# Start-up of the fused GLA/HGRN2 layer: loading of the first weight pieces and the norm weight, RMS statistics of token tile 0, warm-up transposes, and the matching semaphore counts

A Trainium2 kernel in raw Bass, reviewed for correctness before it was run.

## The reference

~~~python
import jax, jax.numpy as jnp
from jax import lax
import numpy as np
D_MODEL = 2048
BATCH = 1
SEQ = 512
DEPTH = 1
D_INNER = D_MODEL
GLA_WIDTH = D_INNER // 2
GLA_HEADS = 4
GLA_HEAD_V = GLA_WIDTH // GLA_HEADS
GLA_HEAD_K = GLA_HEAD_V // 2
GLA_KEY_WIDTH = GLA_HEADS * GLA_HEAD_K
GLA_LOWRANK = 16
GLA_TAU = 16.0
HGRN_WIDTH = D_INNER - GLA_WIDTH
HGRN_EXPAND = 128
HGRN_HEADS = HGRN_WIDTH // HGRN_EXPAND
HGRN_HEAD_V = HGRN_WIDTH // HGRN_HEADS
CHUNK = 64
EPS = 1e-6
SPLIT_SIZES = (GLA_KEY_WIDTH, GLA_KEY_WIDTH, GLA_WIDTH, GLA_WIDTH, GLA_LOWRANK,
               HGRN_WIDTH, HGRN_WIDTH, HGRN_WIDTH, HGRN_WIDTH)
D_PROJ = sum(SPLIT_SIZES)
kernel_name = "hymba_gla_hgrn2_parallel_layer"
def rmsnorm(x, g):
    x32 = x.astype(jnp.float32)
    y = x32 * lax.rsqrt(jnp.mean(x32 * x32, axis=-1, keepdims=True) + EPS)
    return (y * g.astype(jnp.float32)).astype(x.dtype)
def head_rmsnorm(o, g):
    B, T, H, dv = o.shape
    o32 = o.astype(jnp.float32)
    y = o32 * lax.rsqrt(jnp.mean(o32 * o32, axis=-1, keepdims=True) + EPS)
    return y.reshape(B, T, H * dv) * g.astype(jnp.float32)
def split_heads(a, n_heads):
    B, T, D = a.shape
    return a.reshape(B, T, n_heads, D // n_heads)
def chunked_gated_linear_attention(q, k, v, log_g, scale):
    B, T, H, dk = q.shape
    dv = v.shape[-1]
    n_chunks = T // CHUNK
    def to_chunks(a):
        a = a.astype(jnp.float32)
        return a.reshape(B, n_chunks, CHUNK, H, a.shape[-1]).transpose(1, 0, 3, 2, 4)
    qc = to_chunks(q) * scale
    kc, vc, gc = to_chunks(k), to_chunks(v), to_chunks(log_g)
    causal = jnp.tril(jnp.ones((CHUNK, CHUNK), dtype=bool))[:, :, None]
    def step(S, inp):
        q_, k_, v_, g_ = inp
        b = jnp.cumsum(g_, axis=-2)
        diff = b[..., :, None, :] - b[..., None, :, :]
        decay = jnp.exp(jnp.where(causal, diff, -jnp.inf))
        A = jnp.einsum('bhid,bhjd,bhijd->bhij', q_, k_, decay)
        o_intra = jnp.einsum('bhij,bhje->bhie', A, v_)
        o_inter = jnp.einsum('bhid,bhde->bhie', q_ * jnp.exp(b), S)
        b_last = b[..., -1:, :]
        k_dec = k_ * jnp.exp(b_last - b)
        S_new = jnp.exp(b_last)[..., 0, :, None] * S + jnp.einsum('bhjd,bhje->bhde', k_dec, v_)
        return S_new, o_intra + o_inter
    S0 = jnp.zeros((B, H, dk, dv), jnp.float32)
    _, out = lax.scan(step, S0, (qc, kc, vc, gc))
    return out.transpose(1, 0, 3, 2, 4).reshape(B, T, H, dv)
def setup_inputs(seed: int = 0) -> dict:
    key = jax.random.key(seed)
    ks = jax.random.split(key, 12)
    f32 = jnp.float32
    x = jax.random.normal(ks[0], (BATCH, SEQ, D_MODEL), f32)
    norm_w = 1.0 + 0.02 * jax.random.normal(ks[1], (DEPTH, D_MODEL), f32)
    w_in = jax.random.normal(ks[2], (DEPTH, D_MODEL, D_PROJ), f32) * D_MODEL ** -0.5
    gla_w_up = jax.random.normal(ks[3], (DEPTH, GLA_LOWRANK, GLA_KEY_WIDTH), f32) * GLA_LOWRANK ** -0.5
    gla_b_up = 0.1 * jax.random.normal(ks[4], (DEPTH, GLA_KEY_WIDTH), f32)
    gla_norm_w = 1.0 + 0.02 * jax.random.normal(ks[5], (DEPTH, GLA_WIDTH), f32)
    hgrn_lb_logits = 0.5 * jax.random.normal(ks[6], (DEPTH + 1, HGRN_WIDTH), f32)
    hgrn_norm_w = 1.0 + 0.02 * jax.random.normal(ks[7], (DEPTH, HGRN_WIDTH), f32)
    w_out = jax.random.normal(ks[8], (DEPTH, D_INNER, D_MODEL), f32) * D_INNER ** -0.5
    final_norm_w = 1.0 + 0.02 * jax.random.normal(ks[9], (D_MODEL,), f32)
    return {"x": x, "norm_w": norm_w, "w_in": w_in, "gla_w_up": gla_w_up,
            "gla_b_up": gla_b_up, "gla_norm_w": gla_norm_w,
            "hgrn_lb_logits": hgrn_lb_logits, "hgrn_norm_w": hgrn_norm_w,
            "w_out": w_out, "final_norm_w": final_norm_w}
def reference(x, norm_w, w_in, gla_w_up, gla_b_up, gla_norm_w, hgrn_lb_logits,
              hgrn_norm_w, w_out, final_norm_w):
    offsets = [int(o) for o in np.cumsum(SPLIT_SIZES)[:-1]]
    lb_all = jnp.cumsum(jax.nn.softmax(hgrn_lb_logits.astype(jnp.float32), axis=0), axis=0)
    for l in range(DEPTH):
        h = rmsnorm(x, norm_w[l])
        proj = h @ w_in[l]
        gq, gk, gv, gg, glr, hq, hf, hi, hg = jnp.split(proj, offsets, axis=-1)
        log_a = jax.nn.log_sigmoid((glr @ gla_w_up[l] + gla_b_up[l]).astype(jnp.float32)) / GLA_TAU
        o_a = chunked_gated_linear_attention(
            split_heads(gq, GLA_HEADS), split_heads(gk, GLA_HEADS),
            split_heads(gv, GLA_HEADS), split_heads(log_a, GLA_HEADS),
            GLA_HEAD_K ** -0.5)
        o_a = head_rmsnorm(o_a, gla_norm_w[l]) * jax.nn.silu(gg.astype(jnp.float32))
        lb = lb_all[l]
        f = lb + (1.0 - lb) * jax.nn.sigmoid(hf.astype(jnp.float32))
        o_b = chunked_gated_linear_attention(
            split_heads(hq, HGRN_HEADS), split_heads(1.0 - f, HGRN_HEADS),
            split_heads(hi, HGRN_HEADS), split_heads(jnp.log(f), HGRN_HEADS),
            HGRN_EXPAND ** -0.5)
        o_b = head_rmsnorm(o_b, hgrn_norm_w[l]) * jax.nn.silu(hg.astype(jnp.float32))
        mixed = jnp.concatenate([o_a, o_b], axis=-1).astype(x.dtype)
        x = x + mixed @ w_out[l]
    return rmsnorm(x, final_norm_w)
_drawn_inputs = setup_inputs
def setup_inputs(seed=0):
    import zlib
    import numpy as np
    out = dict(_drawn_inputs(seed))
    spreads = {}
    factors = {'gla_b_up': 3.589, 'gla_norm_w': 7.445, 'hgrn_norm_w': 7.912, 'final_norm_w': 2.786}
    for name, (base, spread) in spreads.items():
        noise = np.random.default_rng([zlib.crc32(name.encode()), seed]).standard_normal(out[name].shape)
        drawn = base * np.exp(spread * noise) if base else spread * noise
        out[name] = __import__('jax').numpy.asarray(drawn.astype(out[name].dtype))
    for name, factor in factors.items():
        out[name] = (out[name] * factor).astype(out[name].dtype)
    return out
~~~

## The kernel before

This version passed the check below.

Parts that the change does not touch are left out, as marked.

~~~python
from contextlib import ExitStack
import concourse.bass as bass
from concourse import mybir
ALU = mybir.AluOpType
ACT = mybir.ActivationFunctionType
F32 = mybir.dt.float32
F32R = mybir.dt.float32r
U8 = mybir.dt.uint8
P = 128
T = 512
D = 2048
NT = T // P
KT = D // P
GLA_H, HG_H = 4, 8
LOWRANK = 16
TAU = 16.0
EPS = 1e-6
SCALE = float(P) ** -0.5
GW = 512
PK = 2
NP = KT // PK
RAW, SPL = 2, 4
LEAD = 3
C_GQ, C_GK, C_GV, C_GG = 0, 512, 1024, 2048
C_LR = 3072
C_HQ, C_HF, C_HI, C_HG = 3088, 4112, 5136, 6160
G_V, G_A, G_C, G_E, G_F, G_END = 0, 2, 4, 8, 12, 16
HP = NP // 2
LNEXP = "natural_log_exp_and_others"
QUAD = 4
LV = {3: 16, 4: 32, 5: 64}
NL, PACKED = 5, 4
NEXP, NARG = 9, 7
N_EXP, N_ARG = {3: 7, 4: 8, 5: 9}, {3: 5, 4: 6, 5: 7}
R_LOG, R_BUP, R_GNW, R_HNW, R_END = 0, 16, 20, 28, 36
NB, BW = 4, P // 4
LATER = [(0, 3 * QUAD), (6 * QUAD, 2 * QUAD), (10 * QUAD, QUAD)]
QW = P * 3 // 2
KL = [0, 1, 1, 2, 1]
T_HQ, T_HF, T_GA = 8, 16, 20
LN_SHIFT = 2
D_SUMS = {"S1": ("A21", "A22"), "S2": ("S1", "A11"), "S3": ("A11", "A21"), "S4": ("S2", "A12")}
D_PRODUCTS = [("W", "A12", "B21"), ("X", "A11", "B11"), ("Y", "S1", "X1"), ("X", "S2", "X2"), ("Z", "A22", "X4"),
              ("X", "S3", "X3"), ("W", "S4", "B22")]
D_ADDS = (3, 5)
D_N, ND = G_C * NP, 4 * len(D_PRODUCTS)
def first_piece(G):
    return G * NP if isinstance(G, int) and G < G_C else G * NP + ND
F_N = first_piece(G_F)
HT = T // 2
OPERANDS = [("S1", 0), ("A11", 0), ("S3", 0), ("S2", 0), ("A11", 1), ("S3", 1), ("A12", 0), ("A22", 0), ("S4", 0),
            ("A12", 1), ("S1", 1), ("S2", 1), ("A22", 1), ("S4", 1)]
SUMS = [("S3", 0), ("S1", 0), ("S2", 0), ("S3", 1), ("S4", 0), ("S1", 1), ("S2", 1), ("S4", 1)]
PRODUCTS = [("Z", "A11"), ("W", "A12"), ("X", "A11"), ("Y", "S1"), ("X", "S2"), ("W", "A22"), ("Y", "S4"), ("X", "S3"),
            ("Z", "S2"), ("Y", "S1"), ("Z", "S3"), ("W", "A22"), ("Y", "S4"), ("X", "A12")]
ADDS_ON = (4, 6, 7, 8, 10, 12)
TAKEN_FIRST = {4: 2, 5: 1, 6: 3, 7: 4, 8: 0, 9: 6, 10: 8, 11: 5, 12: 9, 13: 7}
BLOCKS = {"B11": (0, 0), "B12": (0, 1), "B21": (1, 0), "B22": (1, 1)}
COPIED = [("X1", "B11"), ("X3", "B12"), ("X2", "B22"), ("X4", "B21")]
ADDED = [("X1", "B12"), ("X3", "B22"), ("X2", "X1"), ("X4", "X2")]
XS = [name for name, _ in COPIED]
WEIGHTS = [(1, "B11"), (0, "B21"), (0, "B11"), (0, "X1"), (0, "X2"), (0, "X4"), (0, "B22"), (0, "X3"),
           (1, "X2"), (1, "X1"), (1, "X3"), (1, "X4"), (1, "B22"), (1, "B21")]
N_SUMS = 2 * NP
TAKES = [[(0, 2, 1)], [(0, 0, 1)], [(0, 0, 1)], [(1, 1, 1)], [(0, 1, -1)], [(1, 0, 1)], [(0, 1, 1)],
         [(1, 0, 1), (1, 1, -1)], [(0, 3, -1)], [(1, 3, 1)], [(1, 2, 1), (1, 3, -1)], [(1, 2, 1)], [(0, 3, 1)],
         [(0, 2, 1)]]
NPROD = len(PRODUCTS)
QP = 4
NF = NPROD * QP
G_MIN = -50.0
LB_MIN = 2.0 ** -60
EXL = {3: 0, 4: 1, 5: 0}
# ... lines 74 to 82 left out
def hymba_kernel(nc, x, norm_w, w_in, gla_w_up, gla_b_up, gla_norm_w, lb_logits, hgrn_norm_w, w_out,
                 final_norm_w, out):
    with ExitStack() as ctx:
        place = {}
        def sb(name, shape, dt=F32):
            place[name] = -(-nc.sbuf_base // 32) * 32
            return ctx.enter_context(nc.sbuf_tensor(name, shape, dt))
        def ps(name):
            return ctx.enter_context(nc.psum_tensor(name, [P, 512], F32))
        def sem(name):
            return ctx.enter_context(nc.semaphore(name))
# ... lines 94 to 138 left out
        w_sum = nc.dram_tensor("w_sum", (3, len(XS), QP, P, PK, GW), F32, kind="Internal").ap()
        vd = nc.dram_tensor("vd", (16, P, NT, P), F32, kind="Internal").ap()
# ... lines 141 to 151 left out
        po = ps("po")
        st = ps("st")
        side = [sc[0], sc[1], po, st]
        xin = feat[:, 0:16, :].rearrange("p (t a) n -> p t (a n)", t=NT)
        nwb = feat[:, 16:20, :].rearrange("p a n -> p (a n)")
        nrow = val[0:1, 0:2, :].rearrange("p a n -> p (a n)")
        ones = kd[:, 0:P]
        sq_hi = lrw.rearrange("p k r -> p (k r)")
        junk = feat[:, 20:24, :].rearrange("p a n -> p (a n)")
        lr_raw = bcum[:, 0:KT * LOWRANK].rearrange("p (k r) -> p k r", k=KT)
        wup = ex[1]
        lr3 = sq_lo
        wup3 = sq_hi
# ... lines 165 to 237 left out
        z_ps, z_abs = sem("z_ps"), sem("z_abs")
        hi_ok, lo_ok, piece_done = sem("hi_ok"), sem("lo_ok"), sem("piece_done")
        full = sem("full")
        free = [sem(f"free{c}") for c in range(4)]
        g_ok = sem("g_ok")
        gate_ok = sem("gate_ok")
        nb_ps, nb_ok, nb_ok_act, y_sq = sem("nb_ps"), sem("nb_ok"), sem("nb_ok_act"), sem("y_sq")
        arg_ok, exp_ok, kd_ok = sem("arg_ok"), sem("exp_ok"), sem("kd_ok")
        kT_ps, kT_ok = sem("kT_ps"), sem("kT_ok")
        lvl_ok, sc_ps, sc_ok = sem("lvl_ok"), sem("sc_ps"), sem("sc_ok")
        u_ps, s_ok, o_ps = sem("u_ps"), sem("s_ok"), sem("o_ps")
        sq_ok, ms_ps, rstd_ok = sem("sq_ok"), sem("ms_ps"), sem("rstd_ok")
        sq_cut, o_ok = sem("sq_cut"), sem("o_ok")
# ... lines 251 to 265 left out
        def wait_bank(eng, G, c):
            if c < 3:
                eng.wait_ge(full, G * 3 + (c + 1))
            else:
                eng.wait_ge(piece_done, first_piece(G) + NP)
        def queries(l):
            return ql[0 if l in (0, PACKED) else 1]
        def values_in(at):
            return v_in if at["nx"] == 2 else vh_in
        GLA_AT = [dict(H=0, X=0), dict(H=1, X=2), dict(H=2, X=4), dict(H=4, X=7)]
        HG_AT = [dict(H=3, X=6), dict(H=5, X=9)]
# ... lines 277 to 286 left out
        def _(sp):
            def group(src, col, G, pieces=range(NP)):
                for p in pieces:
                    n = first_piece(G) + p
                    s = p % RAW
                    last = QP if isinstance(G, int) and G == G_C and p < RAW else RAW
                    if not (isinstance(n, int) and n < RAW):
                        sp.wait_ge(lo_ok, n - last + 1)
                    rows = src[p * PK * P:(p + 1) * PK * P, bass.ds(col, GW)]
                    sp.dma_start(raw[:, s, :, :], rows.rearrange("(k p) n -> p k n", p=P)).then_inc(raw_in[s], 16)
            sp.dma_start(nrow, norm_w.rearrange("(o n) -> o n", o=1)).then_inc(nw_in, 16)
            def x_tile(t):
                sp.dma_start(xin[:, t, :], x[t * P:(t + 1) * P, :]).then_inc(x_in[t], 16)
            x_tile(0)
            group(w_in, C_GV, G_V, range(0, 2))
            x_tile(1)
            group(w_in, C_GV, G_V, range(2, 4))
            x_tile(2)
            x_tile(3)
            group(w_in, C_GV, G_V, range(4, NP))
            group(w_in, C_GV + GW, G_V + 1)
            group(w_in, C_GQ, G_A)
            group(w_in, C_GK, G_A + 1)
            for d in range(ND):
                idx, q = d // QP, d % QP
                name = D_PRODUCTS[idx][2]
                if idx == 0:
                    sp.wait_ge(lo_ok, D_N + d - RAW + 1)
                    sp.dma_start(raw[:, q % RAW, :, :], weight_piece(2, name, q)).then_inc(raw_in[q % RAW], 16)
                    continue
                if idx > 1:
                    sp.wait_ge(lo_ok, D_N + d - QP + 1)
                elif q < RAW:
                    sp.wait_ge(lo_ok, D_N + q + RAW + 1)
                if name in XS and q == 0:
                    sp.wait_ge(w_added[2 * len(XS) + XS.index(name)], 16 * QP)
                sp.dma_start(wslot(q), weight_piece(2, name, q)).then_inc(chain_in[q], 16)
            for i in range(2):
                group(w_in, i * GW + C_HQ, i * 2 + G_C)
# ... lines 326 to 328 left out
            with sp.Fori(0, 2) as i:
                group(w_in, i * GW + C_HG, i + (G_E + 2))
            sp.wait_ge(norm_ok, 16)
            for t in range(2):
                sp.dma_start(y[t], x[t * P:(t + 1) * P, :]).then_inc(x2_in[t], 16)
            for f in range(NF):
                idx, q = f // QP, f % QP
                if idx == 0:
                    sp.wait_ge(lo_ok, F_N + f - RAW + 1)
                    sp.dma_start(raw[:, q % RAW, :, :], weight_piece(*WEIGHTS[0], q)).then_inc(raw_in[q % RAW], 16)
                    continue
                if idx == 1 and q < RAW:
                    sp.wait_ge(lo_ok, F_N + q + RAW + 1)
                elif idx == 1:
                    sp.wait_ge(op_lo, op_count("S4", 0))
                else:
                    sp.wait_ge(lo_ok, F_N + f - QP + 1)
                pair, name = WEIGHTS[idx]
                if name in XS and q == 0:
                    sp.wait_ge(w_added[pair * len(XS) + XS.index(name)], 16 * QP)
                sp.dma_start(wslot(q), weight_piece(pair, name, q)).then_inc(chain_in[q], 16)
                if f in (13, 15):
                    t = f // 2 - 4
                    sp.wait_ge(op_lo, op_count("S4", 1))
                    sp.dma_start(y[t], x[t * P:(t + 1) * P, :]).then_inc(x2_in[t], 16)
                if f == 22:
                    sp.dma_start(fnb, final_norm_w.partition_broadcast(P)).then_inc(fn_in, 16)
            for j, t in enumerate((2, 3, 0, 1)):
                sp.wait_ge(yn, j + 1)
                sp.dma_start(out[t * P:(t + 1) * P, D // 2:], y[t][:, D // 2:]).then_inc(out_done, 16)
                sp.wait_ge(y_left, j + 1)
                sp.dma_start(out[t * P:(t + 1) * P, 0:D // 2], y[t][:, 0:D // 2]).then_inc(out_done, 16)
            sp.wait_ge(out_done, 2 * 16 * NT)
        @block.gpsimd
        def _(pool):
# ... lines 364 to 423 left out
        def _(pe):
# ... lines 425 to 452 left out
            def by_tile(G, pieces, before=lambda p, c: None, after=lambda p, c: None):
                for c in range(4):
                    for p in pieces:
                        if c == 0:
                            pe.wait_ge(lo_ok, G * NP + (p + 1))
                        before(p, c)
                        products(p, c, True)
# ... lines 460 to 530 left out
                    todo.setdefault(at["U"][xx], []).append(update(xx))
                    todo.setdefault(at["O"][xx], []).append(outputs(xx))
                todo.setdefault(at["M"], []).append(meansq)
                return todo
            pe.wait_ge(ones_ok, 1)
            pe.wait_ge(nw_in, 16)
            for j in range(4):
                pe.matmul(main[j][:, :], ones[0:1, :], nrow[:, j * 512:(j + 1) * 512], start=True,
                          stop=True).then_inc(nb_ps, 1)
            pe.wait_ge(consts, 1)
            def transposes(t, half):
                pe.wait_ge(xn_ok, 2 * t + half + 1)
                for j in (2 * half, 2 * half + 1):
                    if t:
                        pe.wait_ge(xt_lo, 4 * (t - 1) + j + 1)
                    for k in range(4 * j, 4 * j + 4):
                        mm = pe.transpose(side[j][:, (k % 4) * P:(k % 4 + 1) * P], xin[:, t, k * P:(k + 1) * P],
                                          ident[:, :])
                    mm.then_inc(xt_ps, 1)
            def before(p, c):
                if p == 0 and c % 2 == 0:
                    pe.wait_ge([nb_ok, nb_ok_act][c // 2], 2)
                if p % 2 == 0:
                    pe.wait_ge(xt_lo, 4 * c + p // 2 + 1)
            def after(p, c):
                if c == 0:
                    if p == 1:
                        transposes(0, 1)
# ... lines 559 to 561 left out
                        transposes(1, 1)
                elif p == 1 and c < 3:
                    for half in range(2):
                        transposes(c + 1, half)
            def filler(n):
                for _ in range(n):
                    pe.transpose(main[1][:, 0:P], ident[:, :], ident[:, :])
            def low_rank():
                pe.wait_ge(lrw_ok, 1)
                for k in range(KT):
                    pe.matmul(st[0:2 * LOWRANK, :], lrw[:, k, :], h_hi[:, k, :], start=(k == 0), stop=False)
                    mm = pe.matmul(st[0:2 * LOWRANK, :], lrw[:, k, :], h_lo[:, k, :], start=False, stop=(k == KT - 1))
                mm.then_inc(lr_ps, 1)
            def parameters():
                pe.wait_ge(par_in, 64)
                pe.transpose(po[:, 0:R_END], prow[0:R_END, 0:P], ident[0:R_END, 0:R_END]).then_inc(par_ps, 1)
            def decay_inputs():
                pe.wait_ge(lr_ok, 1)
                for h, bank in enumerate(side):
                    pe.matmul(bank[:, :], wup3[0:6 * LOWRANK, h * P:(h + 1) * P], lr3[0:6 * LOWRANK, :],
                              start=True, stop=True).then_inc(z_ps, 1)
            pe.wait_ge(nb_ok, 2)
            filler(4)
            transposes(0, 0)
            filler(8)
            by_tile(0, range(HP), before, after)
            pe.wait_ge(xt_lo, KT)
            group(0, True, {31: [parameters]}, range(HP, NP))
            group(1, True, {8: [low_rank], 16: [decay_inputs]})
# ... lines 591 to 607 left out
            for idx, (_, name, _) in enumerate(D_PRODUCTS):
# ... lines 609 to 613 left out
                for q in range(QP):
                    if name[0] == "S":
                        pe.wait_ge(d_low, d_sum(name) + q + 1)
                    pe.wait_ge(lo_ok, D_N + idx * QP + q + 1)
                    d_piece(idx, q)
            pe.wait_ge(d_out, 3)
# ... lines 620 to 629 left out
            def hg_pair(m):
                todo = {}
                for u in range(2):
                    z = 16 * u
                    todo |= head_tasks(hg_at(m, u) | dict(T=z, L=[z + 4, z + 4, z + 4, z + 8, z + 8], U=[z + 3],
                                                          O=[z + 11], M=z + 15 - u))
# ... lines 636 to 639 left out
            group(G_E + 3, False)
            def out_piece(idx, q, halves=(0, 1), cols=slice(0, GW), other=None):
                bank, name = PRODUCTS[idx]
                for kk in range(PK):
# ... lines 644 to 653 left out
            for idx in range(NPROD):
                name = PRODUCTS[idx][1]
                if idx in (2, 3):
                    for c in (2 * idx - 4, 2 * idx - 3):
                        pe.wait_ge(free[c], G_F)
                if idx in TAKEN_FIRST:
                    pe.wait_ge(taken, TAKEN_FIRST[idx] + 1)
                for q in range(QP):
                    if q % 2 == 0:
                        pe.wait_ge(op_lo, op_count(name, q // 2))
                    pe.wait_ge(lo_ok, F_N + idx * QP + q + 1)
                    if idx < NPROD - 1:
                        out_piece(idx, q).then_inc(piece_done, 1)
# ... lines 667 to 675 left out
        def _(act):
            step = Steps(act, a_step)
            def split(G, p):
                q = p + LEAD
                if isinstance(G, int) and G * NP + q >= G_END * NP:
                    return
                extra = (first_piece(G) - G * NP if isinstance(G, int) else ND) and QP // RAW * 16
                act.wait_ge(raw_in[q % RAW], G * (NP // RAW * 16) + extra + 16 * (q // RAW + 1))
                if not (isinstance(G, int) and G * NP + q < SPL):
                    act.wait_ge(piece_done, first_piece(G) + (q - SPL + 1))
                act.activation(w_hi[:, q % SPL, :, :], raw[:, q % RAW, :, :], ACT.Copy).then_inc(hi_ok, 1)
            def group(G, tasks, take, first=0):
                for p in range(NP):
                    if p >= first:
                        split(G, p)
                    for f in tasks.get(p, ()):
                        f()
# ... lines 693 to 697 left out
            def head(at, q_tile):
                H, X, nx, slot, n = at["H"], at["X"], at["nx"], at["slot"], at["n"]
                def e(n_arg, dst, src, scale=1.0):
                    act.wait_ge(arg_ok, H * NARG + n_arg)
                    act.activation(dst, src, ACT.Exp, scale=scale).then_inc(exp_ok, 1)
                def decay():
                    r = feat[:, n + T_HF, :]
                    act.activation(gdec[:, :], r, ACT.Ln, bias=lb[:, bass.ds(n, 1)],
                                   scale=oml[:, bass.ds(n, 1)]).then_inc(g_ok, 1)
                    act.activation(r, r, ACT.Identity, bias=oml[:, bass.ds(n, 1)],
                                   scale=noml[:, bass.ds(n, 1)]).then_inc(k_ok, 1)
                def values():
                    for xx in range(nx):
                        to = vst[xx] if nx == 2 else vst_h[slot]
                        act.dma_start(to[:, :, :], vd[bass.ds(at["R"] + xx, 1), :, :, :].rearrange(
                            "o p c n -> p (o c) n")).then_inc(values_in(at)[xx if nx == 2 else slot], 16)
                def early():
                    e(2, ex[2][:, 0:3 * P], ex[2][:, 0:3 * P])
                    e(2, ex[3][:, 0:3 * P], bcum[:, P:T])
# ... lines 717 to 725 left out
                def keys():
                    act.wait_ge(kT_ps, H + 1)
                    act.activation(kdT[:, :], st[:, 0:3 * P], ACT.Copy).then_inc(kT_ok, 1)
                def take(xx):
                    def f():
                        act.wait_ge(o_ps, X + (xx + 1))
                        act.activation(feat[:, q_tile + xx, :], po[:, :], ACT.Copy)
                        if nx == 2 and xx == 0:
                            act.activation(sq_first[:, :], po[:, :], ACT.Square).then_inc(po_read, 1)
                            return
                        if nx == 1:
                            act.activation(sq_hi, po[:, :], ACT.Square).then_inc(o_ok, 1)
                            act.wait_ge(o_ok, H + 1)
                        act.activation(po[:, :], po[:, :], ACT.Square).then_inc(sq_ok, 1)
                        if nx == 2:
                            act.wait_ge(sq_sum, n + 1)
                            act.activation(sq_hi, po[:, :], ACT.Copy).then_inc(o_ok, 1)
                    return f
                def rstd():
                    act.wait_ge(ms_ps, H + 1)
                    act.activation(po[:, :], po[:, :], ACT.Ln, bias=cst[:, 0:1],
                                   scale=2.0 ** -LN_SHIFT / (P * nx)).then_inc(ln_ok, 1)
                    act.wait_ge(ln_ok, H + 1)
                    act.activation(po[:, :], po[:, :], ACT.Exp, bias=cst[:, 1:2], scale=-0.5).then_inc(rstd_ok, 1)
                return dict(decay=decay, early=early, values=values, level=level, quads=quads, keys=keys, take=take, rstd=rstd)
            act.preload_act_table_set("sqrt_and_others")
            act.wait_ge(cst_ok, 1)
            def broadcast(j):
                act.wait_ge(nb_ps, j + 1)
                act.activation(nwb[:, j * 512:(j + 1) * 512], main[j][:, :], ACT.Copy).then_inc(nb_ok_act, 1)
            def squares(t):
                act.wait_ge(x_in[t], 16)
                step(act.activation(junk, xin[:, t, :], ACT.Square, accum_out=rs[:, t:t + 1]))
                step(act.activation(rs[:, t:t + 1], rs[:, t:t + 1], ACT.Sqrt, bias=cst[:, 2:3], scale=1.0 / D))
                act.sem_inc(xss, 1)
            def highs(t, js=range(4)):
                for j in js:
                    act.wait_ge(xt_ps, 4 * t + j + 1)
                    act.activation(h_hi[:, 4 * j:4 * j + 4, t * P:(t + 1) * P],
                                   side[j][:, :].rearrange("p (a n) -> p a n", a=4), ACT.Copy).then_inc(xt_hi, 1)
            squares(0)
            split(0, -3)
            broadcast(2)
            highs(0, [0])
            broadcast(3)
            split(0, -2)
            highs(0, [1])
            squares(1)
            split(0, -1)
            highs(0, [2, 3])
            split(0, 0)
# ... lines 777 to 797 left out
            def low_rank():
# ... lines 799 to 803 left out
                act.activation(wup3[n:2 * n, :], wup[0:n, :], ACT.Copy)
                act.activation(wup3[0:n, :], wup[0:n, :], ACT.Copy).then_inc(lr_hi, 1)
            def decays():
                for h, bank in enumerate(side):
# ... lines 808 to 814 left out
                    act.sem_inc(z_abs, 1)
            def store(tile, scale=1.0, func=ACT.Copy):
                def f(c):
                    act.activation(feat[:, tile(c), :], main[c][:, :], func, scale=scale).then_inc(free[c], 1)
                return f
            def values_out(half, c):
                def f():
                    act.wait_ge(free[c], G_V + half + 1)
                    act.dma_start(vd[4 * half:4 * half + 4, :, c, :].rearrange("x p n -> p x n"),
                                  val[:, c, half * GW:(half + 1) * GW].rearrange("p (x n) -> p x n", x=4)).then_inc(
                        v_out, 16)
                return f
# ... lines 827 to 829 left out
            def sum_high(name, n):
                def f():
                    if name == "S3" and n == 0:
                        act.wait_ge(v_out, 128)
                    act.wait_ge(d_summed, d_sum(name) + n + 1)
                    act.activation(d_operand(name, n)[0], d_v[n % 2], ACT.Copy).then_inc(d_high, 1)
                return f
            built = [(name, n) for name in ("S1", "S2", "S3") for n in range(4)]
            group(G_A, {p: [values_out(1, c) for c in range(4) if c == p - 1] + [sum_high(*b) for b in built[:p][-1:]]
                        for p in range(NP)}, store(lambda c: 2 * c, SCALE))
            group(G_A + 1, {p: [sum_high(*built[7 + p])] for p in range(5)}, store(lambda c: 2 * c + 1))
            def hi_tiles(need, slot, half, tile):
                def f():
                    act.wait_ge(d_out, need)
# ... lines 844 to 847 left out
            def copies(pieces, slot, bank):
                def f():
                    act.wait_ge(piece_done, D_N + pieces)
                    for a in range(2):
                        mm = act.activation(feat[:, slot + a, :], d_banks[bank][a][:, :], ACT.Copy)
# ... lines 853 to 857 left out
            todo |= {4: [copies(4, 12, "W")], 12: [copies(12, 14, "Y")],
                     23: [lambda: act.wait_ge(d_low, 16), copies(20, 16, "Y"), copies(20, 18, "Z")], 10: [hi_tiles(1, 12, 0, 0)], 26: [hi_tiles(3, 16, 1, 2), hi_tiles(3, 18, 0, 2)]}
            for d in range(LEAD, ND + LEAD):
                if d < ND:
                    idx, q = d // QP, d % QP
                    if idx == 0:
                        act.wait_ge(raw_in[q % RAW], 16 * (D_N // RAW + q // RAW + 1))
                    else:
                        act.wait_ge(chain_in[q], 16 * idx)
                    act.wait_ge(piece_done, D_N + d - SPL + 1)
                    act.activation(w_hi[:, q, :, :], raw[:, q % RAW, :, :] if idx == 0 else wslot(q),
                                   ACT.Copy).then_inc(hi_ok, 1)
                else:
                    split(G_C, d - ND - LEAD)
# ... lines 872 to 895 left out
            todo = gla_steps(0)
            todo[0] = [lambda: act.wait_ge(piece_done, D_N + ND), lambda: act.wait_ge(v_out, 128), gla_head(0)["values"]]
            todo[1] = [hi_tiles(4, 14, 1, 0)] + todo[1]
            group(G_C, todo, store(lambda c: T_HQ + c, SCALE))
# ... lines 900 to 917 left out
            def silu(c):
                act.activation(main[c][:, :], main[c][:, :], ACT.Silu).then_inc(gate_ok, 1)
            with act.Fori(0, 2) as i:
                group(i + G_E, hg_pair(i * 2 + 2), silu)
            group(G_E + 2, hg_pair(6, False), silu)
            def high(name, b):
                def f():
# ... lines 925 to 929 left out
                    value, hi, _ = operand(name, b)
                    act.activation(hi, value, ACT.Copy).then_inc(op_hi, 1)
                return f
            group(G_E + 3, {1: [high("S1", 0)], 2: [high("A11", 0), high("S3", 0)], 3: [high("S2", 0)],
                            4: [high("A11", 1), high("S3", 1)], 6: [high("A12", 0), high("A22", 0)],
                            7: [high("S4", 0)]}, silu)
            def out_split(f):
                if f >= NF:
                    return
                idx, q = f // QP, f % QP
                if idx == 0:
                    act.wait_ge(raw_in[q % RAW], 16 * (G_F * NP // RAW + QP // RAW + q // RAW + 1))
                else:
                    act.wait_ge(chain_in[q], 16 * (len(D_PRODUCTS) - 1 + idx))
                act.wait_ge(piece_done, F_N + f - SPL + 1)
                src = raw[:, q % RAW, :, :] if idx == 0 else wslot(q)
                act.activation(w_hi[:, q, :, :], src, ACT.Copy).then_inc(hi_ok, 1)
            def out_squares(t, cols, j, need):
                def f():
                    act.wait_ge(taken, need + 1)
# ... lines 950 to 978 left out
            def scaled(t, j):
                def f():
                    act.wait_ge(y_fn, j + 1)
                    act.activation(y[t][:, p0], y[t][:, p0], ACT.Copy,
                                   scale=rs[:, 4 * t + 2:4 * t + 3]).then_inc(y_left, 1)
                return f
            todo = {0: [high("A12", 1)], 1: [high("S1", 1)], 2: [high("S2", 1)], 3: [high("A22", 1)],
# ... lines 986 to 1003 left out
        def _(dve):
            step = Steps(dve, v_step)
            def split(G, p):
                q = p + LEAD
                if isinstance(G, int) and G * NP + q >= G_END * NP:
                    return
                dve.wait_ge(hi_ok, first_piece(G) + (q + 1))
                dve.tensor_tensor(w_lo[:, q % SPL, :, :], raw[:, q % RAW, :, :], w_hi[:, q % SPL, :, :],
                                  ALU.subtract).then_inc(lo_ok, 1)
            def group(G, tasks, take, first=0):
                for p in range(NP):
                    if p >= first:
                        split(G, p)
                    for f in tasks.get(p, ()):
                        f()
                for c in range(4):
                    wait_bank(dve, G, c)
                    take(c)
                for f in tasks.get("end", ()):
                    f()
            def head(at, q_tile, k_tile, g_tile):
                H, X, nx, slot, n = at["H"], at["X"], at["nx"], at["slot"], at["n"]
                quads_in = at["quads_in"]
                q, k = feat[:, q_tile, :], feat[:, k_tile, :]
                def halves(ap, s):
# ... lines 1029 to 1053 left out
                def arg(l):
# ... lines 1055 to 1060 left out
                    dve.tensor_tensor(eq, bq, ref, ALU.subtract).then_inc(arg_ok, 1)
                def scale(l):
                    s = LV[l]
                    dve.wait_ge(exp_ok, H * NEXP + N_EXP[l])
# ... lines 1065 to 1068 left out
                    if l == 3:
                        dve.tensor_tensor(keys, kh, ek, ALU.mult)
                        dve.tensor_tensor(queries(l)[:, 0:T // 2].rearrange("p (b s) -> p b s", s=s), qh, eq,
                                          ALU.mult).then_inc(lvl_ok, 1)
                        return
                    def half(ap):
                        v = ap.rearrange("p (c h n) -> p c h n", h=2, n=P // 2)[:, :, l - PACKED, :]
                        return v.rearrange("p c (b s) -> p c b s", s=s)
# ... lines 1077 to 1119 left out
                def args():
                    if nx == 1:
                        dve.wait_ge(g_ok, n + 1)
                    dve.tensor_tensor_scan(bcum[:, :], reset[:, :], gdec[:, :] if nx == 1 else feat[:, g_tile, :],
                                           0.0, ALU.mult, ALU.add).then_inc(arg_ok, 1)
                def ends():
                    dve.wait_ge(arg_ok, H * NARG + 1)
# ... lines 1127 to 1132 left out
                    dve.scalar_tensor_tensor(out=ex[0][:, :].rearrange("p (b r) -> p b r", r=4),
                                             in0=mid.rearrange("p (b o) -> p b o", o=1).to_broadcast([P, P, 4]),
                                             scalar=-0.5, in1=b4, op0=ALU.mult, op1=ALU.add).then_inc(arg_ok, 1)
                def early():
                    if nx == 1:
                        dve.wait_ge(k_ok, n + 1)
                    dve.wait_ge(exp_ok, H * NEXP + 1)
                    dve.wait_ge(arg_ok, H * NARG + 3)
                    dve.tensor_tensor(kd[:, :], k[:, 0:3 * P], ex[2][:, 0:3 * P], ALU.mult).then_inc(kd_ok, 1)
                    dve.wait_ge(exp_ok, H * NEXP + 2)
                    dve.tensor_tensor(qe[slot][:, :], q[:, P:T], ex[3][:, 0:3 * P], ALU.mult)
# ... lines 1144 to 1147 left out
                    dve.wait_ge(exp_ok, H * NEXP + 4)
                    dve.tensor_tensor(ql[0][:, :], q, ex[0][:, :], ALU.mult).then_inc(lvl_ok, 1)
                    arg(3)
                def states(xx):
                    def f():
                        dve.wait_ge(u_ps, X + (xx + 1))
                        dve.tensor_copy(state[:, 0:P], st[:, 0:P]).then_inc(s_step, 1)
                        for c in (1, 2):
                            dve.wait_ge(s_step, (X + xx) * 2 + c)
                            dve.scalar_tensor_tensor(out=state[:, c * P:(c + 1) * P], in0=state[:, (c - 1) * P:c * P],
                                                     scalar=dec[:, slot, c - 1:c], in1=st[:, c * P:(c + 1) * P],
                                                     op0=ALU.mult, op1=ALU.add).then_inc(s_step if c == 1 else s_ok, 1)
                    return f
                def cut():
# ... lines 1162 to 1167 left out
                def norm():
                    dve.wait_ge(rstd_ok, H + 1)
                    for xx in range(nx):
                        o = feat[:, q_tile + xx, :]
                        dve.scalar_tensor_tensor(out=o, in0=o, scalar=par[:, bass.ds(at["R"] + (R_GNW + xx), 1)],
                                                 in1=po[:, :], op0=ALU.mult, op1=ALU.mult).then_inc(norm_ok, 1)
                def of(f):
                    return lambda l: lambda: f(l)
                return dict(quads=quad_scale, args=args, ends=ends, early=early, norm=norm, states=states, cut=cut, arg=of(arg),
                            scale=of(scale), scores=of(scores))
            for j, v in enumerate((EPS * 2.0 ** -LN_SHIFT, -0.5 * LN_SHIFT * LN2, EPS, 1.0)):
                step(dve.memset(cst[:, j:j + 1], v))
            dve.sem_inc(cst_ok, 1)
            dve.wait_ge(ones_ok, 1)
            dve.tensor_copy(ones_r[:, :], ones).then_inc(onesr_ok, 1)
            def normalise(t, half):
                h = slice(half * D // 2, (half + 1) * D // 2)
                if half == 0:
                    dve.wait_ge(xss, t + 1)
                    step(dve.reciprocal(rs[:, t:t + 1], rs[:, t:t + 1]))
                dve.scalar_tensor_tensor(out=xin[:, t, h], in0=xin[:, t, h], scalar=rs[:, t:t + 1], in1=nwb[:, h],
                                         op0=ALU.mult, op1=ALU.mult).then_inc(xn_ok, 1)
            def lows(t, js=range(4)):
                for j in js:
                    dve.wait_ge(xt_hi, 4 * t + j + 1)
                    h = (slice(None), slice(4 * j, 4 * j + 4), slice(t * P, (t + 1) * P))
                    dve.tensor_tensor(h_lo[h], side[j][:, :].rearrange("p (a n) -> p a n", a=4), h_hi[h],
                                      ALU.subtract).then_inc(xt_lo, 1)
            for j in range(2):
                dve.wait_ge(nb_ps, j + 1)
                dve.tensor_copy(nwb[:, j * 512:(j + 1) * 512], main[j][:, :]).then_inc(nb_ok, 1)
            dve.wait_ge(nb_ok, 2)
            normalise(0, 0)
            split(0, -3)
            lows(0, [0])
            split(0, -2)
            dve.wait_ge(nb_ok_act, 2)
            normalise(0, 1)
            lows(0, [1])
            normalise(1, 0)
            split(0, -1)
            lows(0, [2])
            split(0, 0)
# ... lines 1211 to 1219 left out
            step(dve.tensor_tensor(lrw[:, :, LOWRANK:], lr_raw, lrw[:, :, 0:LOWRANK], ALU.subtract))
            dve.sem_inc(lrw_ok, 1)
            def values(half):
                def f(c):
                    dve.tensor_copy(val[:, c, bass.ds(half * GW, GW)], main[c][:, :]).then_inc(free[c], 1)
                return f
            group(0, {}, values(0), 1)
            dve.wait_ge(par_ps, 1)
            step(dve.tensor_copy(par[:, :], po[:, 0:R_END]))
            l0, l1 = par[:, 0:HG_H], par[:, HG_H:2 * HG_H]
            step(dve.tensor_tensor(lb[:, :], l0, l1, ALU.max))
            step(dve.tensor_tensor(lbt[:, 0:HG_H], l0, lb[:, :], ALU.subtract))
            step(dve.tensor_tensor(lbt[:, HG_H:2 * HG_H], l1, lb[:, :], ALU.subtract))
# ... lines 1233 to 1282 left out
            def d_take(pieces, copied, outs):
                def f():
                    dve.wait_ge(piece_done, D_N + pieces)
                    dve.wait_ge(d_copied, copied)
                    for slot, bank, sign in outs:
# ... lines 1288 to 1292 left out
            def again():
                dve.wait_ge(piece_done, D_N + 3 * QP)
            def gla_head(h):
                return head(gla_at(h), 2 * h, 2 * h + 1, T_GA + h)
# ... lines 1297 to 1302 left out
            for d in range(LEAD, ND + LEAD):
                if d < ND:
                    idx, q = d // QP, d % QP
                    dve.wait_ge(hi_ok, D_N + d + 1)
                    dve.tensor_tensor(w_lo[:, q, :, :], raw[:, q % RAW, :, :] if idx == 0 else wslot(q),
                                      w_hi[:, q, :, :], ALU.subtract).then_inc(lo_ok, 1)
# ... lines 1309 to 1497 left out
def kernel(x, norm_w, w_in, gla_w_up, gla_b_up, gla_norm_w, hgrn_lb_logits, hgrn_norm_w, w_out, final_norm_w):
# ... lines 1499 to 1511 left out
    for name, a in given.items():
        a = np.ascontiguousarray(a)
        arrays[f"in_{name}"] = a
        args[name] = nc.dram_tensor(f"in_{name}", a.shape, mybir.dt.from_np(a.dtype), kind="ExternalInput").ap()
    args["out"] = nc.dram_tensor("out_y", (T, D), F32, kind="ExternalOutput").ap()
# ... lines 1517 to 1520 left out
~~~

## The change

The change shortens the time before the first projection matmuls. Weight pieces 2 and 3 load without waiting into an unused part of `val`, and the right half of the norm weight arrives by a broadcast DMA instead of PE and ScalarE work. Tile 0 of x is loaded and squared in halves, and its first quarter is normalised and transposed early. The warm-up transposes move to a bank that nobody reads, one VectorE split is deferred behind the first value copies, and every later `raw_in` threshold drops by one DMA.

~~~diff
--- before.py
+++ after.py
@@ -154,8 +154,9 @@
         side = [sc[0], sc[1], po, st]
         xin = feat[:, 0:16, :].rearrange("p (t a) n -> p t (a n)", t=NT)
         nwb = feat[:, 16:20, :].rearrange("p a n -> p (a n)")
         nrow = val[0:1, 0:2, :].rearrange("p a n -> p (a n)")
+        first_raw = val[:, 2:4, :].rearrange("p s (k n) -> p s k n", k=PK)
         ones = kd[:, 0:P]
         sq_hi = lrw.rearrange("p k r -> p (k r)")
         junk = feat[:, 20:24, :].rearrange("p a n -> p (a n)")
         lr_raw = bcum[:, 0:KT * LOWRANK].rearrange("p (k r) -> p k r", k=KT)
@@ -240,9 +241,11 @@
         full = sem("full")
         free = [sem(f"free{c}") for c in range(4)]
         g_ok = sem("g_ok")
         gate_ok = sem("gate_ok")
-        nb_ps, nb_ok, nb_ok_act, y_sq = sem("nb_ps"), sem("nb_ok"), sem("nb_ok_act"), sem("y_sq")
+        nb_ps, nb_ok, nb_in, y_sq = sem("nb_ps"), sem("nb_ok"), sem("nb_in"), sem("y_sq")
+        x_left, xq_ok = sem("x_left"), sem("xq_ok")
+        first_in = [sem(f"first_in{s}") for s in range(RAW)]
         arg_ok, exp_ok, kd_ok = sem("arg_ok"), sem("exp_ok"), sem("kd_ok")
         kT_ps, kT_ok = sem("kT_ps"), sem("kT_ok")
         lvl_ok, sc_ps, sc_ok = sem("lvl_ok"), sem("sc_ps"), sem("sc_ok")
         u_ps, s_ok, o_ps = sem("u_ps"), sem("s_ok"), sem("o_ps")
@@ -289,17 +292,25 @@
                 for p in pieces:
                     n = first_piece(G) + p
                     s = p % RAW
                     last = QP if isinstance(G, int) and G == G_C and p < RAW else RAW
-                    if not (isinstance(n, int) and n < RAW):
-                        sp.wait_ge(lo_ok, n - last + 1)
+                    if not (isinstance(n, int) and n < 2 * RAW):
+                        early = RAW if isinstance(n, int) and n < 3 * RAW else 0
+                        sp.wait_ge(lo_ok, n - last - early + 1)
                     rows = src[p * PK * P:(p + 1) * PK * P, bass.ds(col, GW)]
+                    if isinstance(n, int) and RAW <= n < 2 * RAW:
+                        sp.dma_start(first_raw[:, s, :, :], rows.rearrange("(k p) n -> p k n", p=P)).then_inc(
+                            first_in[s], 16)
+                        continue
                     sp.dma_start(raw[:, s, :, :], rows.rearrange("(k p) n -> p k n", p=P)).then_inc(raw_in[s], 16)
             sp.dma_start(nrow, norm_w.rearrange("(o n) -> o n", o=1)).then_inc(nw_in, 16)
             def x_tile(t):
                 sp.dma_start(xin[:, t, :], x[t * P:(t + 1) * P, :]).then_inc(x_in[t], 16)
-            x_tile(0)
+            for a in range(2):
+                h = slice(a * D // 2, (a + 1) * D // 2)
+                sp.dma_start(xin[:, 0, h], x[0:P, h]).then_inc((x_left, x_in[0])[a], 16)
             group(w_in, C_GV, G_V, range(0, 2))
+            sp.dma_start(nwb[:, D // 2:], norm_w[D // 2:].partition_broadcast(P)).then_inc(nb_in, 16)
             x_tile(1)
             group(w_in, C_GV, G_V, range(2, 4))
             x_tile(2)
             x_tile(3)
@@ -533,24 +544,27 @@
                 todo.setdefault(at["M"], []).append(meansq)
                 return todo
             pe.wait_ge(ones_ok, 1)
             pe.wait_ge(nw_in, 16)
-            for j in range(4):
+            for j in range(2):
                 pe.matmul(main[j][:, :], ones[0:1, :], nrow[:, j * 512:(j + 1) * 512], start=True,
                           stop=True).then_inc(nb_ps, 1)
             pe.wait_ge(consts, 1)
             def transposes(t, half):
-                pe.wait_ge(xn_ok, 2 * t + half + 1)
                 for j in (2 * half, 2 * half + 1):
+                    if t == 0 and j == 0:
+                        pe.wait_ge(xq_ok, 1)
+                    else:
+                        pe.wait_ge(xn_ok, 2 * t + half + 1)
                     if t:
                         pe.wait_ge(xt_lo, 4 * (t - 1) + j + 1)
                     for k in range(4 * j, 4 * j + 4):
                         mm = pe.transpose(side[j][:, (k % 4) * P:(k % 4 + 1) * P], xin[:, t, k * P:(k + 1) * P],
                                           ident[:, :])
                     mm.then_inc(xt_ps, 1)
             def before(p, c):
-                if p == 0 and c % 2 == 0:
-                    pe.wait_ge([nb_ok, nb_ok_act][c // 2], 2)
+                if p == 0 and c == 0:
+                    pe.wait_ge(nb_ok, 2)
                 if p % 2 == 0:
                     pe.wait_ge(xt_lo, 4 * c + p // 2 + 1)
             def after(p, c):
                 if c == 0:
@@ -564,9 +578,9 @@
                     for half in range(2):
                         transposes(c + 1, half)
             def filler(n):
                 for _ in range(n):
-                    pe.transpose(main[1][:, 0:P], ident[:, :], ident[:, :])
+                    pe.transpose(main[3][:, 0:P], ident[:, :], ident[:, :])
             def low_rank():
                 pe.wait_ge(lrw_ok, 1)
                 for k in range(KT):
                     pe.matmul(st[0:2 * LOWRANK, :], lrw[:, k, :], h_hi[:, k, :], start=(k == 0), stop=False)
@@ -579,10 +593,9 @@
                 pe.wait_ge(lr_ok, 1)
                 for h, bank in enumerate(side):
                     pe.matmul(bank[:, :], wup3[0:6 * LOWRANK, h * P:(h + 1) * P], lr3[0:6 * LOWRANK, :],
                               start=True, stop=True).then_inc(z_ps, 1)
-            pe.wait_ge(nb_ok, 2)
-            filler(4)
+            filler(7)
             transposes(0, 0)
             filler(8)
             by_tile(0, range(HP), before, after)
             pe.wait_ge(xt_lo, KT)
@@ -679,12 +692,19 @@
                 q = p + LEAD
                 if isinstance(G, int) and G * NP + q >= G_END * NP:
                     return
                 extra = (first_piece(G) - G * NP if isinstance(G, int) else ND) and QP // RAW * 16
-                act.wait_ge(raw_in[q % RAW], G * (NP // RAW * 16) + extra + 16 * (q // RAW + 1))
+                first = isinstance(G, int) and RAW <= G * NP + q < 2 * RAW
+                if first:
+                    act.wait_ge(first_in[q % RAW], 16)
+                elif isinstance(G, int) and G * NP + q < RAW:
+                    act.wait_ge(raw_in[q % RAW], 16)
+                else:
+                    act.wait_ge(raw_in[q % RAW], G * (NP // RAW * 16) + extra + 16 * (q // RAW))
                 if not (isinstance(G, int) and G * NP + q < SPL):
                     act.wait_ge(piece_done, first_piece(G) + (q - SPL + 1))
-                act.activation(w_hi[:, q % SPL, :, :], raw[:, q % RAW, :, :], ACT.Copy).then_inc(hi_ok, 1)
+                act.activation(w_hi[:, q % SPL, :, :], (first_raw if first else raw)[:, q % RAW, :, :],
+                               ACT.Copy).then_inc(hi_ok, 1)
             def group(G, tasks, take, first=0):
                 for p in range(NP):
                     if p >= first:
                         split(G, p)
@@ -749,11 +769,8 @@
                     act.activation(po[:, :], po[:, :], ACT.Exp, bias=cst[:, 1:2], scale=-0.5).then_inc(rstd_ok, 1)
                 return dict(decay=decay, early=early, values=values, level=level, quads=quads, keys=keys, take=take, rstd=rstd)
             act.preload_act_table_set("sqrt_and_others")
             act.wait_ge(cst_ok, 1)
-            def broadcast(j):
-                act.wait_ge(nb_ps, j + 1)
-                act.activation(nwb[:, j * 512:(j + 1) * 512], main[j][:, :], ACT.Copy).then_inc(nb_ok_act, 1)
             def squares(t):
                 act.wait_ge(x_in[t], 16)
                 step(act.activation(junk, xin[:, t, :], ACT.Square, accum_out=rs[:, t:t + 1]))
                 step(act.activation(rs[:, t:t + 1], rs[:, t:t + 1], ACT.Sqrt, bias=cst[:, 2:3], scale=1.0 / D))
@@ -762,13 +779,17 @@
                 for j in js:
                     act.wait_ge(xt_ps, 4 * t + j + 1)
                     act.activation(h_hi[:, 4 * j:4 * j + 4, t * P:(t + 1) * P],
                                    side[j][:, :].rearrange("p (a n) -> p a n", a=4), ACT.Copy).then_inc(xt_hi, 1)
-            squares(0)
+            act.wait_ge(x_left, 16)
+            step(act.activation(junk[:, 0:D // 2], xin[:, 0, 0:D // 2], ACT.Square, accum_out=rs[:, 4:5]))
+            step(act.activation(rs[:, 4:5], rs[:, 4:5], ACT.Identity, bias=cst[:, 2:3], scale=1.0 / D))
+            act.wait_ge(x_in[0], 16)
+            step(act.activation(junk[:, 0:D // 2], xin[:, 0, D // 2:], ACT.Square, accum_out=rs[:, 0:1]))
+            step(act.activation(rs[:, 0:1], rs[:, 0:1], ACT.Sqrt, bias=rs[:, 4:5], scale=1.0 / D))
+            act.sem_inc(xss, 1)
             split(0, -3)
-            broadcast(2)
             highs(0, [0])
-            broadcast(3)
             split(0, -2)
             highs(0, [1])
             squares(1)
             split(0, -1)
@@ -860,9 +881,9 @@
             for d in range(LEAD, ND + LEAD):
                 if d < ND:
                     idx, q = d // QP, d % QP
                     if idx == 0:
-                        act.wait_ge(raw_in[q % RAW], 16 * (D_N // RAW + q // RAW + 1))
+                        act.wait_ge(raw_in[q % RAW], 16 * (D_N // RAW + q // RAW))
                     else:
                         act.wait_ge(chain_in[q], 16 * idx)
                     act.wait_ge(piece_done, D_N + d - SPL + 1)
                     act.activation(w_hi[:, q, :, :], raw[:, q % RAW, :, :] if idx == 0 else wslot(q),
@@ -937,9 +958,9 @@
                 if f >= NF:
                     return
                 idx, q = f // QP, f % QP
                 if idx == 0:
-                    act.wait_ge(raw_in[q % RAW], 16 * (G_F * NP // RAW + QP // RAW + q // RAW + 1))
+                    act.wait_ge(raw_in[q % RAW], 16 * (G_F * NP // RAW + QP // RAW + q // RAW))
                 else:
                     act.wait_ge(chain_in[q], 16 * (len(D_PRODUCTS) - 1 + idx))
                 act.wait_ge(piece_done, F_N + f - SPL + 1)
                 src = raw[:, q % RAW, :, :] if idx == 0 else wslot(q)
@@ -1007,19 +1028,23 @@
                 q = p + LEAD
                 if isinstance(G, int) and G * NP + q >= G_END * NP:
                     return
                 dve.wait_ge(hi_ok, first_piece(G) + (q + 1))
-                dve.tensor_tensor(w_lo[:, q % SPL, :, :], raw[:, q % RAW, :, :], w_hi[:, q % SPL, :, :],
+                first = isinstance(G, int) and RAW <= G * NP + q < 2 * RAW
+                dve.tensor_tensor(w_lo[:, q % SPL, :, :], (first_raw if first else raw)[:, q % RAW, :, :],
+                                  w_hi[:, q % SPL, :, :],
                                   ALU.subtract).then_inc(lo_ok, 1)
-            def group(G, tasks, take, first=0):
+            def group(G, tasks, take, first=0, last=NP):
                 for p in range(NP):
-                    if p >= first:
+                    if first <= p < last:
                         split(G, p)
                     for f in tasks.get(p, ()):
                         f()
                 for c in range(4):
                     wait_bank(dve, G, c)
                     take(c)
+                for p in range(last, NP):
+                    split(G, p)
                 for f in tasks.get("end", ()):
                     f()
             def head(at, q_tile, k_tile, g_tile):
                 H, X, nx, slot, n = at["H"], at["X"], at["nx"], at["slot"], at["n"]
@@ -1179,15 +1204,16 @@
                 step(dve.memset(cst[:, j:j + 1], v))
             dve.sem_inc(cst_ok, 1)
             dve.wait_ge(ones_ok, 1)
             dve.tensor_copy(ones_r[:, :], ones).then_inc(onesr_ok, 1)
-            def normalise(t, half):
-                h = slice(half * D // 2, (half + 1) * D // 2)
-                if half == 0:
+            def normalise(t, half, cols=slice(0, D // 2)):
+                h = slice(half * D // 2 + cols.start, half * D // 2 + cols.stop)
+                if half == 0 and cols.start == 0:
                     dve.wait_ge(xss, t + 1)
                     step(dve.reciprocal(rs[:, t:t + 1], rs[:, t:t + 1]))
                 dve.scalar_tensor_tensor(out=xin[:, t, h], in0=xin[:, t, h], scalar=rs[:, t:t + 1], in1=nwb[:, h],
-                                         op0=ALU.mult, op1=ALU.mult).then_inc(xn_ok, 1)
+                                         op0=ALU.mult, op1=ALU.mult).then_inc(
+                                             xn_ok if cols.stop == D // 2 else xq_ok, 1)
             def lows(t, js=range(4)):
                 for j in js:
                     dve.wait_ge(xt_hi, 4 * t + j + 1)
                     h = (slice(None), slice(4 * j, 4 * j + 4), slice(t * P, (t + 1) * P))
@@ -1196,13 +1222,14 @@
             for j in range(2):
                 dve.wait_ge(nb_ps, j + 1)
                 dve.tensor_copy(nwb[:, j * 512:(j + 1) * 512], main[j][:, :]).then_inc(nb_ok, 1)
             dve.wait_ge(nb_ok, 2)
-            normalise(0, 0)
+            normalise(0, 0, slice(0, 512))
+            normalise(0, 0, slice(512, D // 2))
             split(0, -3)
             lows(0, [0])
             split(0, -2)
-            dve.wait_ge(nb_ok_act, 2)
+            dve.wait_ge(nb_in, 16)
             normalise(0, 1)
             lows(0, [1])
             normalise(1, 0)
             split(0, -1)
@@ -1222,9 +1249,9 @@
             def values(half):
                 def f(c):
                     dve.tensor_copy(val[:, c, bass.ds(half * GW, GW)], main[c][:, :]).then_inc(free[c], 1)
                 return f
-            group(0, {}, values(0), 1)
+            group(0, {}, values(0), 1, NP - 1)
             dve.wait_ge(par_ps, 1)
             step(dve.tensor_copy(par[:, :], po[:, 0:R_END]))
             l0, l1 = par[:, 0:HG_H], par[:, HG_H:2 * HG_H]
             step(dve.tensor_tensor(lb[:, :], l0, l1, ALU.max))
~~~

## The check

The check is the build for the chip, then a run in the instruction-level simulator with its race detector on. The run must end, and the outputs must be finite and agree with the reference within bounds. The ways it can end:

A. it passes
B. a data race: two accesses to the same memory (SBUF, PSUM or DRAM) that nothing orders, a PSUM bank conflict among them
C. a semaphore race: a wait that different increments can meet, or an increment or clear that is not ordered with a wait and can change what the wait sees
D. deadlock or hang: instructions wait on each other for ever, whether the build finds the cycle, the simulator stops, or the run times out
E. NaN or inf turns up in an output or on the way
F. wrong values: finite, but they differ from the reference by more than the check allows
G. a read of memory that was never written or still holds another tile's data, or an access out of bounds
H. the build refuses the kernel: no space, an operand or instruction that the hardware rules do not allow, or a check of the builder such as low-precision accumulation
I. the chip stops the program with an error

## The review, before the run

**Weight slots (RAW = 2).** Pieces 0 and 1 go to `raw`, and pieces 2 and 3 go to `first_raw` with no wait.
- For n = 4 and 5, `n - last - early + 1` gives 1 and 2. The low part of piece 0 (or 1) is then done, and VectorE computed it only after `hi_ok`, so both readers of the slot have finished.
- For n = 6 the wait is 5, so piece 4 is done.

**`raw_in` counts.** Each slot loses exactly one DMA.
- Slot 0 takes pieces 0, 4, 6, 8, 10. ScalarE waits 16 for q < 2, and `16 * (q // RAW)` gives 32 for piece 4 and 80 for piece 10, which is the fifth DMA.
- G = 3, q = 8 (piece 32): 192 + 64 = 256. Fifteen earlier DMAs plus this one make 16.
- D pieces: piece 35 waits 16·(16+1) = 272, the 17th DMA on slot 1.
- `split(G_C, -3)`: 256 + 32 + 0 = 288. Fifteen, plus two from D, plus one make 18.
- Loop groups with a symbolic G take the `else` branch, with `extra` = 32. `out_split` is lowered by the same 16.
- No later DMA on a slot is issued before ScalarE has passed its wait for the earlier one, so no wait can be met by the wrong increment.

**`first_raw` = `val[:, 2:4, :]`.** It is disjoint from `nrow` (`val[0:1, 0:2, :]`). The view is [P, 2, 2, 512], which matches `raw`. SP loads `nrow` from fp32 DRAM, so no cast is involved. ScalarE waits `first_in[s]`, and VectorE waits `hi_ok` 3 and 4. The overwrite by `values(0)` at c = 2, 3 comes after `full` or `piece_done`, which PE reaches only after `lo_ok`.

**Norm weight.** PE now broadcasts only j = 0, 1, so `nb_ps` reaches 2, and VectorE waits 1 and 2. The right half of `nwb` arrives by DMA on `nb_in`, and `dve.wait_ge(nb_in, 16)` precedes `normalise(0, 1)`. All later readers and writers follow through VectorE. The broadcast source has the same form as the existing `fnb` load.

**PSUM.** Filler now writes `main[3]`. ScalarE's `broadcast` calls are gone, so nothing reads that bank before its product group. PE waits `nb_ok` 2 before its first product in `main[0]`, which also covers `main[1]`. The identity is covered by `consts`.

**Tile 0.** `x_left` and `x_in[0]` are separate semaphores, and ScalarE waits on both before `xss`. `junk` is reused only across a `step`. The result is sqrt(ss_right/D + (ss_left/D + EPS)), which is right. `rs` column 4 exists, since `scaled` uses `rs[:, 4 * t + 2:...]`, and it is free this early.

**Transposes.** The slice 0:512 increments `xq_ok`, and 512:1024 makes `xn_ok` 1. `normalise(0, 1)` makes it 2. For j = 0 PE waits `xq_ok` 1 and reads columns 0:512. Default calls still increment `xn_ok`, so `2 * t + half + 1` holds for later tiles.

**Deferred split.** With `last = NP - 1`, VectorE does piece 10 after the four value copies. Those copies need pieces only up to 7. SP loads piece 10 after `lo_ok` 9, and ScalarE splits it after `piece_done` 7. PE needs it only in group 1, so there is no cycle. Piece 10 still precedes piece 11, and `lo_ok` keeps its order. The old use of its low slot, piece 6, is covered through `hi_ok`.

**Start-up order.** ScalarE's `squares(1)` follows `highs(0, [1])`, which needs only quarter 1. VectorE needs `xss` 2 only after `lows(0, [1])`. No cycle forms.

**Tables.** The added Identity is a cheap function that every activation set carries, as the Trainium skill's "ScalarE: Activation LUTs" page states, so the preloaded sqrt set serves it.

**Least trust.** The early use of `val[:, 2:4, :]` deserves the least trust, because aliases and GpSimd start-up code outside the excerpt could share it. Next come uses of `raw_in` outside the excerpt. Nothing visible conflicts with either.

A 0.90, B 0.03, C 0.01, D 0.02, E 0.005, F 0.015, G 0.01, H 0.009, I 0.001.

Forecast: A.

## The result

The version passed the check. It also gave the right result on a Trainium2 chip.

## Why

The version passed the check and gave the right result on a chip. The printed lines account for this at the places below. The slips named below were not run.

**`raw_in` thresholds.** Pieces 2 and 3 no longer increment `raw_in`; they increment `first_in[s]`. Each slot therefore has one DMA fewer, and three ScalarE thresholds drop by 16.
- In `split`, piece 4 waits for 32, and slot 0 has had pieces 0 and 4.
- In the D pieces, d = 3 waits for 16·(16 + 1) = 272. Slot 1 has had 15 pieces of the first four groups and then two D pieces, 17 in all.
- At f = 0 the wait is 16·(48 + 2) = 800. Slot 0 has had 47 group DMAs, two D pieces and this one, 50 in all.

Had the D line kept its `+ 1`, ScalarE would wait at d = 3 for 288 on slot 1. The 18th DMA there belongs to group `G_C`. In SP's code order that group comes after the D loop, and the D loop's second product has `sp.wait_ge(lo_ok, D_N + q + RAW + 1)`. At q = 1 this asks for `lo_ok` 36, which needs the high part of piece 35, the very one ScalarE would be holding back. That would be a deadlock.

**Reuse of the weight slots.** For n = 4 and 5 the wait `n - last - early + 1` is 1 and 2, which marks pieces 0 and 1 as split. The bound `n < 3 * RAW` ends the relaxation there. For n = 6 the wait is 5, so piece 4 has left slot 0. One more `RAW` in that bound would give a wait of 3, and the DMA could overwrite piece 4 while it was being read.

**`first_raw` on `val`.** Rows 2 and 3 of `val` do not meet `nrow`, which lies in rows 0 and 1. `values(0)` overwrites them only after `wait_bank`. PE gets that far only past `lo_ok` for all eight pieces of the group, so both readers have finished.

**Warm-up bank.** `filler(7)` now runs without `pe.wait_ge(nb_ok, 2)`. VectorE may then still be copying `main[0]` and `main[1]` to `nwb`. The filler writes `main[3]`, whose reader `broadcast(3)` is gone. Left on `main[1]`, it could have overwritten that bank before or during VectorE's read, since nothing would have ordered the two. The first true product still waits for `nb_ok` 2 in `before`.

**Tile 0.** The first quarter increments `xq_ok`, and only the slice that ends at `D // 2` increments `xn_ok`. If both had incremented `xn_ok`, and j = 0 had waited on it too, every later wait `2 * t + half + 1` would be met one increment early. The transpose for j = 0 reads columns 0 to 511, exactly the first slice.

**Statistic.** `rs[:, 4:5]` holds the left sum over D plus EPS and serves as the bias of the `Sqrt`, so EPS enters once and both halves count. `step` stands between writer and reader.

**Deferred split.** VectorE's four value copies need pieces 0 to 7 only. Piece 10 is used in group 1, so moving its low part behind the copies closes no cycle, and the order of `lo_ok` stays.

**Not settled.** The GpSimd start-up, the body of `Steps` and the products' start flags are in lines left out; for them the pass alone speaks. No timing is shown, so the gain at start-up is unknown.

## On a chip

A simulator pass leaves open how the chip behaves at its own pace. The Trainium skill's "PSUM — Partial Sum Buffer" page says that two engines on one bank and quadrant at once raise an error and can spoil data, so the move of the unwaited warm-up to `main[3]` has to hold by construction; the printed lines show no other engine on `main[3]` before its first products. The chip result reported here was right; whether the start became faster rests on nothing shown.

## The review in hindsight

The review was right. The step that decided it was the recount of `raw_in`: "Each slot loses exactly one DMA." It then tested the new thresholds against the number of DMAs in the early pieces, in a D piece and at `split(G_C, -3)`, and found 32, 272 and 288 each matched by 2, 17 and 18 DMAs.

Beside that it named the new waits: `lo_ok` 1 and 2 for pieces 4 and 5, `first_in` for pieces 2 and 3, `nb_in` for the right half of `nwb`, `xq_ok` for the first quarter.

One place was thinner. For the last projection it says only that "`out_split` is lowered by the same 16" without counting. The count was within reach: 47 + 2 + 1 = 50 DMAs on slot 0 against 16·50 at f = 0.

The place it trusted least, the early use of `val[:, 2:4, :]`, gave no trouble in the run.

## What to carry to other kernels

When some loads of a running counter move to another semaphore, recount every later threshold on that counter, including those in other loops and those with a symbolic trip number. When a wait is relaxed for a few start-up pieces, check the first piece after the relaxed range against the last occupant of its slot. When a wait is removed ahead of dummy work, make sure the dummy work writes a bank that no other engine may still be reading or writing, or has yet to read.
